# A change to a kernel

A Trainium2 kernel in raw Bass. Each change is traced through the code before it is run; then its result is given, and at the end why.

## The inputs

From the reference program:

~~~python
D_MODEL = 1024
BATCH = 1
SEQ = 256
DEPTH = 1
N_MIXERS = 4
EPS = 1e-6
CONV_WIDTH = 31
HGRN_EXPAND = 128
HGRN_HEADS = D_MODEL // HGRN_EXPAND
HGRN_CHUNK = 64
POOL_WINDOWS = (2, 4, 8, 16)
POOL_GROUPS = len(POOL_WINDOWS)
POOL_DIM = D_MODEL // POOL_GROUPS
SB_HEADS = 16
SB_HEAD_DIM = D_MODEL // SB_HEADS
SB_BLOCK = 128
MOE_GROUPS = 4
MOE_EXPERTS_PER_GROUP = 8
MOE_EXPERTS = MOE_GROUPS * MOE_EXPERTS_PER_GROUP
MOE_TOP_K = 2
MOE_HIDDEN = D_MODEL // 2
MOE_BLOCK = 128
DEPTH_2 = 2
N_A = DEPTH_2 // 2
N_B = DEPTH_2 - N_A
H_A = 16
NOPE_A = 64
ROPE_A = 32
V_A = 64
Q_LORA = 768
KV_LORA = 256
WIDTH_A = H_A * V_A
QBLOCK = 128
H_B = 16
HD_B = 64
WIDTH_B = H_B * HD_B
MOBA_BLOCK = 256
MOBA_TOPK = 3
QCHUNK = 8
THETA = 10000.0
LN_EPS = 1e-5
RMS_EPS = 1e-6
ALPHA = (2 * DEPTH_2) ** 0.25
BETA = (8 * DEPTH_2) ** (-0.25)
_drawn_inputs = setup_inputs
def setup_inputs(seed=0):
    out = dict(first_inputs(seed))
    for name, value in second_inputs(seed + 1).items():
        if name != "x":
            out[name + "_2"] = value
    return out
def setup_inputs(seed=0):
    import zlib
    import numpy as np
    out = dict(_drawn_inputs(seed))
    spreads = {}
    factors = {'ada_b': 3.007,
     'norm_mix_g': 5.403,
     'conv_b_in': 8.0,
     'conv_b_dw': 7.356,
     'conv_ln_g': 4.909,
     'conv_ln_b': 6.692,
     'moe_b_rg': 8.0,
     'moe_b_re': 8.0,
     'mla_q_norm_2': 8.0,
     'mla_kv_norm_2': 8.0}
    for name, (base, spread) in spreads.items():
        noise = np.random.default_rng([zlib.crc32(name.encode()), seed]).standard_normal(out[name].shape)
        drawn = base * np.exp(spread * noise) if base else spread * noise
        out[name] = __import__('jax').numpy.asarray(drawn.astype(out[name].dtype))
    for name, factor in factors.items():
        out[name] = (out[name] * factor).astype(out[name].dtype)
    return out
~~~

## The kernel

This version passes the check below. Parts that the changes do not touch are left out, as marked.

~~~python
from contextlib import ExitStack
import numpy as np
import concourse.bass as bass
from concourse import mybir
ALU = mybir.AluOpType
ACT = mybir.ActivationFunctionType
F32 = mybir.dt.float32
I32 = mybir.dt.int32
AX = mybir.AxisListType
P = 128
T = 256
NT = T // P
D = 1024
KD = D // P
TAPS = 31
EXPERTS = 32
# ... lines 17 to 21 left out
SLOTS_A = 2 * T
# ... lines 23 to 30 left out
NOPE, ROPE = 64, 32
QK = NOPE + ROPE
HD = 64
# ... lines 34 to 36 left out
SCALE_B = HD ** -0.5
SLOT = 4096
RING = 9
RING_C = 7
# ... lines 41 to 47 stand in the diff
GATES_AT = 13
C_IDENT, C_ONES = 0, P
R_STRICT, R_IOTA = 0, P
R_IOTA32 = R_IOTA
R_IOTA2 = P + SLOTS_A
R_COLS = 2 * P + SLOTS_A
# ... lines 54 to 59 left out
COL = {}
_at = 0
for _name, _n in VECTORS:
    COL[_name] = _at
    _at += _n
PAR = _at
def two_blocks(nc, A, out):
    with ExitStack() as ctx:
        def sb(name, shape, dt=F32):
            return ctx.enter_context(nc.sbuf_tensor(name, shape, dt))
        sems = {}
        def sem(name):
            if name not in sems:
                sems[name] = ctx.enter_context(nc.semaphore(name))
            return sems[name]
        R0 = RING * SLOT
        R = R0 + KD * T
        arena = sb("arena", [P, R + 13312])
        consts = sb("consts", [P, 2 * P])
        par = sb("par", [P, PAR])
        mod = sb("mod", [P, 48])
# ... lines 81 to 83 left out
        ps = [ctx.enter_context(nc.psum_tensor(f"bank{i}", [P, 512], F32)) for i in range(8)]
        def area(off, k, n):
            return arena[:, off:off + k * n].rearrange("p (k n) -> p k n", k=k)
        ident = consts[:, C_IDENT:C_IDENT + P]
        ones = consts[:, C_ONES:C_ONES + P]
        def col(name, j=0):
            return par[:, COL[name] + j:COL[name] + j + 1]
        a1, a2 = der[:, 8:16], der[:, 16:24]
        own = der[:, 28:40].rearrange("p (b q) -> p b q", b=BODY)
        eps6, eps5 = der[:, 24:25], der[:, 25:26]
        xT = area(R0, KD, T)
        sq = area(R + 2048, KD, T)
        h = area(R + 4096, KD, T)
        u = area(R + 6144, KD, TAPS - 1 + T)
        y = area(R + 8432, KD, T)
        sg = area(R + 10480, 4, T)
        diag = area(R + 11504, DIAGS, P)
        cact = area(R + 13040, KD, 32)
        ada_rows = arena[:, R + 12528:R + 13040]
        std = arena[:, R + 6144:R + 6144 + T]
        scaled = area(R, KD, T)
        h2 = area(R + 4608, KD, T)
        h2_tok = area(R + 6656, NT, D)
        small = arena[:, R + 9216:R + 10240]
        sel = area(R + 10240, NT, SLOTS_A)
        rc = arena[:, R + 12528:R + 12528 + R_COLS]
        wr = arena[:, R + 8704:R + 8704 + KD * CHOICES].rearrange("p (k n) -> p k n", k=KD)
        logit_rows = small[0:CHOICES, 640:640 + T]
        xg = area(R, KD, PADDED)
        xw = [area(R + 4608 + b * KD * WIN, KD, WIN) for b in range(BODY)]
        weighted = [area(R + 6144 + b * NT * P, NT, P) for b in range(BODY)]
        silu_g = arena[0:WIN, R + 6912:R + 6912 + HIDDEN]
        hid = arena[0:WIN, R + 7424:R + 7424 + HIDDEN]
        turned_e = [arena[:, R + 10240 + b * 512:R + 10752 + b * 512] for b in range(BODY)]
# ... lines 118 to 142 left out
        stats = area(R + 12312, NT, 20)
        def slot(s, k=KD, n=512):
            return arena[:, s * SLOT:s * SLOT + k * n].rearrange("p (k n) -> p k n", k=k)
        use, fills, reads = {}, [0] * 8, [0] * 8
        def plan(name, b, readers=1, counted=1):
            use[name] = (b, fills[b], reads[b], reads[b] + readers)
# ... lines 149 to 169 stand in the diff
            for half in range(2):
                plan(("h2tok", t, half), 2 * t + half)
        plan("rank", 4, 1)
        for j in range(KD):
            plan(("gather", j), j % 4)
# ... lines 175 to 220 left out
        def may_fill(pe, name):
            b, _, before, _ = use[name]
            if before:
                pe.wait_ge(sem(f"bank{b}_read"), before)
            return ps[b]
        def filled(eng, name):
            b, n, _, _ = use[name]
            eng.wait_ge(sem(f"bank{b}_full"), n + 1)
            return ps[b]
        def full(name):
            return sem(f"bank{use[name][0]}_full")
        def read(name):
            return sem(f"bank{use[name][0]}_read")
        def moved(eng, name):
            b, _, _, after = use[name]
            eng.wait_ge(sem(f"bank{b}_read"), after)
        def partly_moved(eng, name, n):
            b, _, before, _ = use[name]
            eng.wait_ge(sem(f"bank{b}_read"), before + n)
        def whole(s, n=SLOT):
            return arena[:, s * SLOT:s * SLOT + n]
        chunks = []
        def chunk(name, s, parts, last):
            chunks.append((name, s, parts, last))
        order = [("ada", i) for i in range(4)] + [("glu", i) for i in range(4)] \
            + [("ada", i) for i in range(4, 12)] + [("proj1", 0), ("proj1", 1)]
# ... lines 247 to 253 stand in the diff
                chunk((kind, n), s, [(whole(s), A["w_conv_out"][n])], ("proj1", 4 * n + 3))
        CHUNKS_A = len(chunks)
        assert CHUNKS_A % RING == 0
        def next_c():
            return (RING_C - 1 + len(chunks) - CHUNKS_A) % RING_C
# ... lines 259 to 272 left out
        for kind, w in (("kv", A["w_kv"]), ("in", A["w_in_b"])):
# ... lines 274 to 283 left out
        landed, place, count = {}, {}, [0] * RING
# ... lines 285 to 292 left out
        def arrived(eng, name):
            eng.wait_ge(sem(f"slot{place[name]}"), landed[name])
            return place[name]
# ... lines 296 to 303 left out
            eng.wait_ge(sem("table_ready"), 1)
            most = eng.value_load(table[0:1, EXPERTS:EXPERTS + 1], min_val=0, max_val=T)
            return most > WIN
        S_P1, S_P2, S_W1, S_W2 = 1000, 1002, 1004, 1006
# ... lines 308 to 314 stand in the diff
                    sp.dma_start(dst, src).then_inc(sem(f"slot{s}"), 16)
# ... lines 316 to 322 stand in the diff
                sp.dma_start(whole(s), src).then_inc(sem(f"slot{s}"), 16)
            for e in range(BODY):
                for m in range(3):
                    filled(sp, chunks[CHUNKS_A - RING + 3 * e + m][3])
                    load_matrix(e, e, m)
            with sp.Fori(0, LOOPS - 1) as it:
                for b in range(BODY):
                    sp.wait_ge(gu_full, it * BODY + (b + 1))
                    load_matrix(it * BODY + (BODY + b), b, 0)
                    load_matrix(it * BODY + (BODY + b), b, 1)
                    sp.wait_ge(y_full, it * BODY + (b + 1))
                    load_matrix(it * BODY + (BODY + b), b, 2)
            for b in range(PEELED):
                e = LOOPS * BODY + b
                sp.wait_ge(gu_full, e - BODY + 1)
                load_matrix(e, b, 0)
                load_matrix(e, b, 1)
                sp.wait_ge(y_full, e - BODY + 1)
                load_matrix(e, b, 2)
            with sp.If(overflow(sp)):
                sp.wait_ge(y_full, EXPERTS)
                with sp.Fori(0, EXPERTS) as e:
                    sp.wait_ge(sem("over_done"), e * 3 + 1)
# ... lines 346 to 348 left out
                sp.wait_ge(sem("over_done"), 3 * EXPERTS + 1)
            for i in range(CHUNKS_A, len(chunks)):
# ... lines 351 to 354 left out
                elif s == RING_C - 1:
                    sp.wait_ge(gu_full, LOOPS * BODY)
                elif s < 3 * PEELED:
                    e = LOOPS * BODY + s // 3
                    sp.wait_ge(gu_full if s % 3 < 2 else y_full, e + 1)
                load(i)
            sp.wait_ge(sem("turned"), 2 * KD)
# ... lines 362 to 365 left out
            for t in range(NT):
                for side, lo, hi in (("left", 0, SPLIT), ("right", SPLIT, D)):
                    sp.wait_ge(sem(f"out_{side}"), t + 1)
                    sp.dma_start(out[0, t * P:(t + 1) * P, lo:hi], x_rows[:, t, lo:hi]) \
                        .then_inc(sem("out_done"), 16)
            sp.wait_ge(sem("out_done"), 16 * 2 * NT)
        @block.gpsimd
        def _(pool):
# ... lines 374 to 381 stand in the diff
                                       ALU.mult, ALU.add).then_inc(sem("diag_ready"), 1)
                    made += 1
            pool.wait_ge(sem("diag_used"), made)
            pool.memset(y_e, 0.0).then_inc(sem("zeros_ready"), 1)
# ... lines 386 to 389 left out
            def window(e, r, b, ready):
                place = e if r == 0 else e + (4 + EXPERTS * r)
# ... lines 392 to 394 left out
                at = pool.value_load(table[0:1, bass.ds(place, 1)], min_val=0, max_val=SLOTS_A)
# ... lines 396 to 401 left out
                pool.tensor_copy(xw[b], xg[:, :, bass.ds(at, WIN)]).then_inc(ready, 1)
# ... lines 403 to 409 left out
            pool.sem_inc(sem("over_done"), 1)
# ... lines 411 to 451 left out
            for t in range(NT):
# ... lines 453 to 457 left out
                pool.tensor_tensor(x, x, affine[:, 2, SPLIT:D], ALU.mult).then_inc(sem("right_step"), 1)
                pool.wait_ge(sem("right_step"), 2 * t + 2)
                pool.tensor_tensor(x, x, affine[:, 3, SPLIT:D], ALU.add).then_inc(sem("out_right"), 1)
        @block.scalar
        def _(act):
            act.dma_start(par[:, :], A["vectors"]).then_inc(sem("par_in"), 16)
            act.dma_start(consts[:, :], A["k_base"]).then_inc(sem("consts_in"), 16)
            act.dma_start(brow[:, :], A["router_bias"]).then_inc(sem("router_in"), 16)
            def norm_std(name, n, eps):
                bank = filled(act, name)
                to = std if name in ("ms1", "var1", "ms2") else std2
                act.activation(to, bank[:, 0:T], ACT.Sqrt, bias=eps, scale=1.0 / n).then_inc(read(name), 1)
            act.wait_ge(sem("par_in"), 16)
            act.activation(cact[:, :, :], par[:, COL["c"]:COL["c"] + 8].unsqueeze(2).broadcast_to((P, KD, 32)),
                           ACT.Silu).then_inc(sem("c_ready"), 1)
# ... lines 473 to 511 stand in the diff
                    .then_inc(sem("act_ready"), 1)
            for j in range(KD):
                moved(act, ("proj1", j))
                act.activation(sq[:, j, :], xT[:, j, :], ACT.Square).then_inc(sem("squared2"), 1)
                if j == 0:
                    act.dma_start(rc, A["k_route"]).then_inc(sem("route_in"), 16)
# ... lines 518 to 523 left out
                    .then_inc(sem("h2_ready"), 1)
            for t in range(NT):
                for half in range(2):
                    name = ("h2tok", t, half)
# ... lines 528 to 533 stand in the diff
            act.activation(small[:, 88:90], small[:, 88:90], ACT.Exp).then_inc(sem("pair_exp"), 1)
            for j in range(0, KD, 2):
                bank = filled(act, ("gather", j))
                act.activation(xg[:, j, 0:SLOTS_A], bank[:, :], ACT.Copy).then_inc(read(("gather", j)), 1)
            def silu(full_sem, n, done):
                act.wait_ge(full_sem, n)
                act.activation(silu_g, GU_BANK[WIN:2 * WIN, :], ACT.Silu).then_inc(done, 1)
            def move_turned(full_sem, n, b, done):
                act.wait_ge(full_sem, n)
                act.activation(turned_e[b], T_BANK[:, :], ACT.Copy).then_inc(done, 1)
# ... lines 544 to 559 left out
            for j in range(KD):
                moved(act, ("acc", j // 2))
                act.activation(sq2[:, j, :], xT[:, j, :], ACT.Square).then_inc(sem("squared3"), 1)
            act.dma_start(ac, A["k_mla"]).then_inc(sem("mla_in"), 16)
            act.dma_start(arena[:, R + 12352:R + 12352 + KD * ROPE], A["w_rope"][0]).then_inc(sem("wrope_in"), 16)
# ... lines 565 to 596 left out
            def attention(layer):
                for i in range(HEADS + 2):
                    if i == GATES_AT:
                        for half in range(2):
                            name = ("gates", layer, half)
                            bank = filled(act, name)
                            to = gate[:, 4 + 2 * half:6 + 2 * half, :].rearrange("p j n -> p (j n)")
                            act.activation(to, bank[:, :], ACT.Silu).then_inc(read(name), 1)
                    if i < HEADS:
                        b = i % 4
                        moved(act, ("s", layer, i))
                        act.activation(prob[:, b, 0:P], prob[:, b, 0:P], ACT.Exp, bias=smin[:, b, 0:1],
                                       scale=-1.0, accum_out=ssum[:, b, 0:1]).then_inc(sem("exp_done"), 1)
                        act.activation(prob[:, b, P:3 * P], prob[:, b, P:3 * P], ACT.Exp, bias=smin[:, b, 1:2],
                                       scale=-1.0, accum_out=ssum[:, b, 1:2]).then_inc(sem("exp_done"), 1)
# ... lines 612 to 623 left out
            def turned_back(t):
                name = ("back", t, 0)
                bank = filled(act, name)
                for j in range(KD // 2):
                    act.activation(xT[:, j, t * P:(t + 1) * P], bank[:, j * P:(j + 1) * P], ACT.Identity,
                                   bias=col("ln_b_2", j), scale=col("ln_g_2", j)).then_inc(read(name), 1)
# ... lines 630 to 634 left out
            for n in range(2):
                for j in range(KD):
# ... lines 637 to 640 left out
                    act.activation(raw_b[:, j, :], bank[:, 0:T], ACT.Copy).then_inc(read(name), 1)
                for w in range(4):
                    name = ("gate", 1, w) if n else ("v2", w // 2, w % 2)
                    bank = filled(act, name)
                    if n:
                        act.activation(gate[:, w, :], bank[:, 0:T], ACT.Silu).then_inc(read(name), 1)
                    else:
                        act.activation(v[:, w // 2, (w % 2) * 512:(w % 2 + 1) * 512], bank[:, :], ACT.Copy) \
                            .then_inc(read(name), 1)
# ... lines 650 to 652 left out
        def _(pe):
            pe.sem_inc(t_full, C_T)
            pe.wait_ge(sem("consts_in"), 16)
            def total(name, src, tiles, ready):
                bank = may_fill(pe, name)
                for k in range(tiles):
                    ready(k)
                    mm = pe.matmul(bank[:, 0:T], ones, src[:, k, :], start=(k == 0), stop=(k == tiles - 1))
                mm.then_inc(full(name), 1)
            def project(name, w, lo, m, rhs, k0=0, n=T, at=0, part=0, tiles=KD, done=True, ready=None):
                bank = ps[use[name][0]]
                for k in range(tiles):
                    if ready:
                        ready(k)
                    mm = pe.matmul(bank[part:part + m, at:at + n], w[:, k, lo:lo + m], rhs[:, k0 + k, :],
# ... lines 668 to 721 stand in the diff
                    may_fill(pe, ("proj1", j))
                    project(("proj1", j), w, (j % 4) * P, P, h,
                            ready=(lambda k: pe.wait_ge(sem("act_ready"), k + 1)) if j == 0 else None)
            total("ms2", sq, KD, lambda k: pe.wait_ge(sem("squared2"), k + 1))
# ... lines 726 to 733 left out
            mm.then_inc(full("logit_rows"), 1)
            def token_major(t, half):
# ... lines 736 to 739 left out
                mm.then_inc(full(name), 1)
# ... lines 741 to 743 left out
            for t in range(NT):
                mm = pe.transpose(bank[:, t * 64:t * 64 + CHOICES], logit_rows[:, t * P:(t + 1) * P],
                                  ident[0:CHOICES, 0:CHOICES])
            mm.then_inc(full("logit"), 1)
# ... lines 748 to 758 stand in the diff
            bank = may_fill(pe, "rank")
            strict = rc[:, R_STRICT:R_STRICT + P]
            picked = small[:, 384:448].rearrange("p (t e) -> p t e", t=NT)
            pe.matmul(bank[:, 0:32], strict, picked[:, 0, :], start=True, stop=True)
            pe.matmul(bank[:, 32:64], ones, picked[:, 0, :], start=True, stop=False)
            pe.matmul(bank[:, 32:64], strict, picked[:, 1, :], start=False, stop=True)
# ... lines 765 to 770 stand in the diff
                for t in range(NT):
                    pe.wait_ge(sem("sel_ready"), t + 1)
                    moved(pe, ("h2tok", t, j // 4))
                    mm = pe.matmul(bank[:, :], h2_tok[:, t, j * P:(j + 1) * P], sel[:, t, :],
                                   start=(t == 0), stop=(t == NT - 1))
                mm.then_inc(full(name), 1)
# ... lines 777 to 793 left out
            def down(b, w):
                for f in range(KF):
                    for half in range(2):
                        mm = pe.matmul(Y_BANK[half * WIN:(half + 1) * WIN, :], hid_t[b][:, f, :],
                                       w[:, f, half * 512:(half + 1) * 512], start=(f == 0), stop=(f == KF - 1),
                                       skip_group_check=True)
# ... lines 800 to 857 left out
            for n in range(2):
                w = slot(arrived(pe, ("cq", n)))
                for j in range(4 * n, 4 * n + 4):
                    may_fill(pe, ("cq", j))
                    project(("cq", j), w, (j % 4) * P, P, xT,
                            ready=(lambda k: pe.wait_ge(sem("x_normed"), k + 1)) if j == 0 else None)
# ... lines 864 to 917 left out
            def attention(layer, q_of, k_of, ready, w):
                for i in range(HEADS + 3):
# ... lines 920 to 937 left out
                    if i >= 3:
                        n = i - 3
                        name = ("o", layer, n // 2)
                        at = HD * (n % 2)
# ... lines 942 to 996 left out
            for n, kind in enumerate(("kv", "in")):
                for j in range(KD):
# ... lines 999 to 1001 left out
                    project(("raw", n, j), w, (j % 4) * P, P, xT,
                            ready=layer_ready if n == j == 0 else None)
# ... lines 1004 to 1029 left out
        def _(dve):
            steps = [0]
            def then(ins):
                steps[0] += 1
                ins.then_inc(sem("vector_step"), 1)
                dve.wait_ge(sem("vector_step"), steps[0])
# ... lines 1036 to 1043 left out
            def rstd_of(name):
                return inverse(name, ps[use[name][0]][:, T:2 * T])
            dve.memset(eps6, EPS).then_inc(sem("eps_ready"), 1)
            dve.memset(eps5, LN_EPS).then_inc(sem("eps_ready"), 1)
# ... lines 1048 to 1113 stand in the diff
                dve.scalar_tensor_tensor(out=y[:, j, :], in0=bank[:, 0:T], scalar=-1.0 / D, in1=y[:, j, :],
                                         op0=ALU.mult, op1=ALU.add).then_inc(sem("centred1"), 1)
            dve.wait_ge(sem("centred1"), KD)
            rstd = rstd_of("var1")
# ... lines 1118 to 1123 stand in the diff
                                         in1=xT[:, j, :], op0=ALU.mult, op1=ALU.add) \
                    .then_inc(read(("proj1", j)), 1)
            rstd = rstd_of("ms2")
            for j in range(KD):
# ... lines 1128 to 1136 left out
            dve.tensor_copy(logit_rows, bank[0:CHOICES, 0:T]).then_inc(read("logit_rows"), 1)
# ... lines 1138 to 1140 left out
            dve.tensor_copy(logit, bank[:, 0:128].rearrange("p (t e) -> p t e", t=NT)[:, :, 0:CHOICES]) \
                .then_inc(read("logit"), 1)
            moved(dve, "logit")
            gmax, m1, m2, mn = small[:, 72:74], small[:, 74:76], small[:, 76:78], small[:, 78:80]
            def first_max(values, n, most, flags, cand, picked):
                then(dve.tensor_reduce(most, values, AX.X, ALU.max))
                then(dve.tensor_tensor(flags, values, wide(most, n), ALU.is_equal))
                for t in range(NT):
                    ins = dve.scalar_tensor_tensor(out=cand[:, t, :], in0=flags[:, t, :], scalar=-64.0,
                                                   in1=iota32[:, 0:n], op0=ALU.mult, op1=ALU.add)
                    if t < NT - 1:
                        ins.then_inc(sem("first_half"), 1)
                        first[0] += 1
                then(ins)
                dve.wait_ge(sem("first_half"), first[0])
                then(dve.tensor_reduce(mn, cand, AX.X, ALU.min))
                then(dve.tensor_tensor(picked, cand, wide(mn, n), ALU.is_equal))
            first = [0]
# ... lines 1159 to 1170 left out
            first_max(em, EXPERTS, m1, flags, cand, oh1)
            then(dve.scalar_tensor_tensor(out=em.rearrange("p t e -> p (t e)"),
                                          in0=oh1.rearrange("p t e -> p (t e)"), scalar=-3 * BIG,
                                          in1=em.rearrange("p t e -> p (t e)"), op0=ALU.mult, op1=ALU.add))
# ... lines 1175 to 1180 stand in the diff
            then(dve.tensor_reduce(gsum, tmp(80, NT, 4), AX.X, ALU.add))
            then(dve.reciprocal(gp, gsum))
            dve.wait_ge(sem("pair_exp"), 1)
            then(dve.tensor_scalar(es, small[:, 88:90], 1.0, None, ALU.add))
# ... lines 1185 to 1194 left out
            dve.tensor_tensor(pos, bank[:, 0:64].rearrange("p (t e) -> p t e", t=NT),
                              start.unsqueeze(1).broadcast_to((P, NT, EXPERTS)), ALU.add).then_inc(read("rank"), 1)
# ... lines 1197 to 1200 left out
            dve.tensor_reduce(small[:, S_P2:S_P2 + 2], flags, AX.X, ALU.add).then_inc(sem("slots_known"), 1)
# ... lines 1202 to 1261 left out
            rstd = rstd_of("ms3")
# ... lines 1263 to 1299 left out
            for g in range(HEADS // 4):
# ... lines 1301 to 1310 left out
                for c in range(4):
                    part = slice(ROPE * c, ROPE * (c + 1))
                    ins = dve.tensor_tensor(qh[NOPE:QK, 4 * g + c, :], q[part], turn[part], ALU.add)
                ins.then_inc(sem("q_ready"), 1)
            mask = ac[:, A_MASK:A_MASK + T]
            def attention(layer, scale):
                for i in range(HEADS + 4):
                    if i < HEADS:
# ... lines 1319 to 1323 left out
                        dve.tensor_tensor_reduce(out=prob[:, b, 0:P], in0=bank[:, 0:P], in1=mask[:, P:T],
                                                 scale=-scale, scalar=3e38, op0=ALU.add, op1=ALU.min,
                                                 accum_out=smin[:, b, 0:1]).then_inc(sem("scores_part"), 1)
                        dve.wait_ge(sem("scores_part"), HEADS * layer + i + 1)
                        dve.tensor_tensor_reduce(out=prob[:, b, P:3 * P], in0=bank[:, P:3 * P], in1=mask,
                                                 scale=-scale, scalar=3e38, op0=ALU.add, op1=ALU.min,
# ... lines 1330 to 1376 left out
            for t in range(NT):
                name = ("back", t, 1)
                bank = filled(dve, name)
                for j in range(KD // 2):
                    dve.tensor_scalar(xT[:, 4 + j, t * P:(t + 1) * P], bank[:, j * P:(j + 1) * P],
                                      col("ln_g_2", 4 + j), col("ln_b_2", 4 + j), ALU.mult, ALU.add) \
                        .then_inc(read(name), 1)
            dve.wait_ge(sem("moba_in"), 16)
            half_hd = HD // 2
            for n in range(2):
                for j in range(KD):
# ... lines 1388 to 1390 left out
                    for lo in range(0, P, half_hd):
                        to = lo + half_hd if lo % HD == 0 else lo - half_hd
                        ins = dve.tensor_tensor(turned[to:to + half_hd, j, :], bank[lo:lo + half_hd, 0:T],
                                                ac[lo:lo + half_hd, A_SIN:A_SIN + T], ALU.mult)
                        if lo < P - half_hd:
                            steps[0] += 1
                            ins.then_inc(sem("vector_step"), 1)
                    ins.then_inc(read(name), 1)
# ... lines 1399 to 1401 left out
                    to = qb if n else kb
# ... lines 1403 to 1405 left out
            out_norm(1)
def tiles(w, n):
    k = w.shape[0] // P
    return w.reshape(k, P, w.shape[1] // n, n).transpose(2, 1, 0, 3).reshape(-1, P, k * n)
# ... lines 1410 to 1422 stand in the diff
        "w_rope": tiles(mla[:, D:D + ROPE], ROPE),
        "w_gate_a": tiles(mla[:, D + ROPE:], 512),
        "w_ukv": tiles(a["mla_w_ukv_2"][0], 2048),
        "w_uq": tiles(a["mla_w_uq_2"][0], 384),
# ... lines 1427 to 1460 left out
def kernel(**inputs):
# ... lines 1462 to 1464 left out
    arrays, A = {}, {}
# ... lines 1466 to 1468 left out
    for name, a in given.items():
        arrays[f"in_{name}"] = a
        A[name] = nc.dram_tensor(f"in_{name}", a.shape, mybir.dt.from_np(a.dtype), kind="ExternalInput").ap()
# ... lines 1472 to 1475 left out
~~~

## The check

Each version is built for the chip and then run in the instruction-level simulator with its race detector on. The run must end, and the outputs must be finite and agree with the reference within bounds. A version can fail by a data race, a semaphore race, a deadlock, NaN or inf, wrong values, a read of memory that it has not written, or a refusal by the build. The simulator fills memory that was never written with NaN and refuses most reads of bytes that still belong to an earlier tile.

## Change 1, to the kernel above

~~~diff
--- before.py
+++ after.py
@@ -41,7 +41,9 @@
 BODY = 3
 LOOPS = EXPERTS // BODY
 PEELED = EXPERTS - LOOPS * BODY
-PE_TAPS = 7
+PE_TAPS = (7, 7, 7, 7, 8, 8, 8, 8)
+LAST = KD - 1
+PE_ORDER = (0, 1, 2, 3, 4, LAST, 5, 6)
 DIAGS = 8
 SPLIT = 640
 ROWS_AT = 13
@@ -149,21 +151,25 @@
             fills[b] += counted
             reads[b] += readers
         plan("ms1", 7)
-        plan(("ada", 0), 6)
-        plan(("mod", 0), 5)
+        for i in range(4):
+            plan(("ada", i), 4 + i % 2)
+            plan(("mod", i), 6)
         for j in range(KD):
             plan(("glu_a", j), 2 * (j % 2))
             plan(("glu_g", j), 2 * (j % 2) + 1)
         for pair in range(KD // 2):
             plan(("conv", pair), 4 + pair % 2, readers=2, counted=0)
-        for g in (1, 2):
-            plan(("ada", g), 5 + g)
-            plan(("mod", g), g - 1)
-        plan("mean1", 6, readers=0)
-        plan("var1", 7)
+        plan("late", 7)
+        for i, b in ((4, 6), (6, 0), (8, 1)):
+            plan(("ada", i), b)
+            plan(("mod", i), b)
+        plan("mean1", 4, readers=0)
+        plan("var1", 5)
         for j in range(KD):
             plan(("proj1", j), j % 4)
         plan("ms2", 7)
+        plan(("ada", 10), 6)
+        plan(("mod", 10), 6)
         plan("logit_rows", 4)
         plan("logit", 5)
         for t in range(NT):
@@ -247,7 +253,7 @@
         for i, (kind, n) in enumerate(order):
             s = i % RING
             if kind == "ada":
-                chunk((kind, n), s, [(whole(s), A["w_ada"][n])], ("ada", n // 4))
+                chunk((kind, n), s, [(whole(s), A["w_ada"][n])], ("ada", n if n < 4 else n - n % 2))
             elif kind == "glu":
                 chunk((kind, n), s, [(whole(s), A["w_glu"][n])], ("glu_g", 2 * n + 1))
             else:
@@ -308,7 +314,6 @@
         block = ctx.enter_context(nc.Block())
         @block.sync
         def _(sp):
-            sp.dma_start(arena[:, R0:R], A["x_columns"]).then_inc(sem("x_in"), 16)
             def load(i):
                 _, s, parts, _ = chunks[i]
                 for dst, src in parts:
@@ -316,7 +321,16 @@
             for i in range(CHUNKS_A):
                 if i >= RING:
                     filled(sp, chunks[i - RING][3])
-                load(i)
+                if chunks[i][0] == ("ada", 3):
+                    half = SLOT // 2
+                    s = chunks[i][1]
+                    sp.dma_start(whole(s, half), A["w_ada"][3][:, 0:half]).then_inc(sem("ada_half"), 16)
+                    sp.dma_start(arena[:, s * SLOT + half:(s + 1) * SLOT], A["w_ada"][3][:, half:SLOT]) \
+                        .then_inc(sem(f"slot{s}"), 16)
+                else:
+                    load(i)
+                if chunks[i][0] == ("ada", 1):
+                    sp.dma_start(arena[:, R0:R], A["x_columns"]).then_inc(sem("x_in"), 16)
             def load_matrix(e, b, m):
                 s = 3 * b + m
                 src = expert_w[m][bass.ds(e, 1)].rearrange("e p n -> p (e n)")
@@ -374,8 +388,8 @@
             pool.wait_ge(sem("consts_in"), 16)
             pool.wait_ge(sem("par_in"), 16)
             made = 0
-            for j in range(KD):
-                for w in range(PE_TAPS):
+            for j in PE_ORDER:
+                for w in range(PE_TAPS[j]):
                     if made >= DIAGS:
                         pool.wait_ge(sem("diag_used"), made - DIAGS + 1)
                     pool.tensor_scalar(diag[:, made % DIAGS, :], ident, col("conv_w_dw", w * KD + j), 0.0,
@@ -473,39 +487,50 @@
             act.wait_ge(sem("x_in"), 16)
             for j in range(KD):
                 act.activation(sq[:, j, :], xT[:, j, :], ACT.Square).then_inc(sem("squared0"), 1)
+            def ada_row(i, at, n):
+                bank = filled(act, ("ada", i))
+                act.activation(ada_rows[:, at * P:(at + n) * P], bank[:, 0:n * P], ACT.Copy) \
+                    .then_inc(read(("ada", i)), 1)
+            ada_row(0, 0, 1)
             act.wait_ge(sem("eps_ready"), 2)
             norm_std("ms1", D, eps6)
-            moved(act, ("mod", 0))
-            for j in range(KD):
-                act.wait_ge(sem("h_scaled"), j + 1)
-                act.activation(h[:, j, :], h[:, j, :], ACT.Identity, bias=mod[:, j:j + 1]) \
-                    .then_inc(sem("h_ready"), 1)
+            for i in (1, 2):
+                ada_row(i, i, 1)
+            for i in range(4):
+                if i == 3:
+                    ada_row(3, 3, 1)
+                act.wait_ge(sem("a1_ready"), i + 1)
+                act.activation(h[:, 2 * i, :], h[:, 2 * i, :], ACT.Identity, bias=mod[:, 2 * i:2 * i + 1],
+                               scale=a1[:, 2 * i:2 * i + 1]).then_inc(sem("h_even"), 1)
             def sigmoid(j):
                 bank = filled(act, ("glu_g", j))
                 if j >= 4:
                     moved(act, ("glu_a", j - 4))
                 act.activation(sg[:, j % 4, :], bank[:, 0:T], ACT.Sigmoid, bias=col("conv_b_in", KD + j)) \
                     .then_inc(read(("glu_g", j)), 1)
-            def convolved(pair):
-                act.wait_ge(sem("conv_done"), 2 * pair + 2)
-                bank = ps[use[("conv", pair)][0]]
-                for c in range(2):
-                    j = 2 * pair + c
-                    act.activation(y[:, j, :], bank[:, c * T:(c + 1) * T], ACT.Identity, bias=col("conv_b_dw", j)) \
-                        .then_inc(read(("conv", pair)), 1)
-            for j in range(5):
+            def convolved(j):
+                act.wait_ge(sem("conv_full"), j + 1)
+                bank = ps[use[("conv", j // 2)][0]]
+                act.activation(y[:, j, :], bank[:, (j % 2) * T:(j % 2 + 1) * T], ACT.Copy) \
+                    .then_inc(read(("conv", j // 2)), 1)
+            for j in range(4):
                 sigmoid(j)
-            convolved(0)
-            sigmoid(5)
-            sigmoid(6)
-            convolved(1)
-            sigmoid(7)
-            convolved(2)
-            convolved(3)
+            for j in range(4):
+                convolved(j)
+                sigmoid(j + 4)
+            convolved(4)
+            ada_row(4, 0, 2)
+            bank = filled(act, "late")
+            act.activation(y[:, LAST, :], bank[:, 0:T], ACT.Copy).then_inc(read("late"), 1)
+            ada_row(6, 2, 2)
+            convolved(5)
+            convolved(6)
             for j in range(KD):
                 act.wait_ge(sem("centred1"), j + 1)
                 act.activation(sq[:, j, :], y[:, j, :], ACT.Square).then_inc(sem("squared1"), 1)
             norm_std("var1", D, eps6)
+            filled(act, ("mod", 4))
+            ada_row(8, 0, 2)
             for j in range(KD):
                 act.wait_ge(sem("normed1"), j + 1)
                 act.activation(h[:, j, :], y[:, j, :], ACT.Silu, bias=col("conv_ln_b", j)) \
@@ -528,6 +553,8 @@
                     bank = filled(act, name)
                     act.activation(h2_tok[:, t, half * 512:(half + 1) * 512], bank[:, :], ACT.Copy) \
                         .then_inc(read(name), 1)
+            filled(act, ("mod", 6))
+            ada_row(10, 2, 2)
             act.wait_ge(sem("group_shifted"), 1)
             act.activation(small[:, 80:88], small[:, 80:88], ACT.Exp).then_inc(sem("group_exp"), 1)
             act.wait_ge(sem("pair_shifted"), 1)
@@ -668,54 +695,81 @@
                                    start=(k == 0), stop=(k == tiles - 1))
                 if done:
                     mm.then_inc(full(name), 1)
-            total("ms1", sq, KD, lambda k: pe.wait_ge(sem("squared0"), k + 1))
-            def ada(g):
+            def ada(first, n):
                 pe.wait_ge(sem("c_ready"), 1)
-                bank = may_fill(pe, ("ada", g))
-                for i in range(4):
-                    w = slot(arrived(pe, ("ada", 4 * g + i)))
+                bank = may_fill(pe, ("ada", first))
+                for i in range(n):
+                    if first == 3:
+                        pe.wait_ge(sem("ada_half"), 16)
+                        w = slot(place["ada", 3])
+                    else:
+                        w = slot(arrived(pe, ("ada", first + i)))
                     for k in range(KD):
+                        if first == 3 and k == KD // 2:
+                            arrived(pe, ("ada", 3))
                         for c in range(4):
                             mm = pe.matmul(bank[32 * c:32 * c + 32, i * P:(i + 1) * P], cact[:, k, :],
                                            w[:, k, c * P:(c + 1) * P], start=(k == 0), stop=(k == KD - 1),
                                            skip_group_check=True)
-                mm.then_inc(full(("ada", g)), 1)
-            def ada_columns(g):
-                bank = may_fill(pe, ("mod", g))
-                moved(pe, ("ada", g))
-                for i in range(4):
-                    mm = pe.transpose(bank[:, i * P:(i + 1) * P], ada_rows[:, i * P:(i + 1) * P], ident)
-                mm.then_inc(full(("mod", g)), 1)
-            ada(0)
-            ada_columns(0)
+                mm.then_inc(full(("ada", first)), 1)
+            def ada_columns(first, at, n, to):
+                bank = may_fill(pe, ("mod", first))
+                moved(pe, ("ada", first))
+                for i in range(n):
+                    mm = pe.transpose(bank[:, to + i * P:to + (i + 1) * P],
+                                      ada_rows[:, (at + i) * P:(at + i + 1) * P], ident)
+                mm.then_inc(full(("mod", first)), 1)
+            ada(0, 1)
+            ada(1, 1)
+            ada_columns(0, 0, 1, 0)
+            total("ms1", sq, KD, lambda k: pe.wait_ge(sem("squared0"), k + 1))
+            ada(2, 1)
+            ada_columns(1, 1, 1, 0)
+            ada_columns(2, 2, 1, 0)
+            ada(3, 1)
+            ada_columns(3, 3, 1, 0)
             def glu(j):
                 w = slot(arrived(pe, ("glu", j // 2)))
                 may_fill(pe, ("glu_a", j))
                 project(("glu_a", j), w, (j % 2) * P, P, h,
-                        ready=(lambda k: pe.wait_ge(sem("h_ready"), k + 1)) if j == 0 else None)
+                        ready=(lambda k: pe.wait_ge(sem("h_odd" if k % 2 else "h_even"), k // 2 + 1))
+                        if j == 0 else None)
                 may_fill(pe, ("glu_g", j))
                 project(("glu_g", j), w, 256 + (j % 2) * P, P, h)
+            made = [0]
             def convolve(j):
-                bank = may_fill(pe, ("conv", j // 2))
+                n = PE_TAPS[j]
+                if j == LAST:
+                    to = may_fill(pe, "late")[:, 0:T]
+                else:
+                    to = ps[use[("conv", j // 2)][0]][:, (j % 2) * T:(j % 2 + 1) * T]
+                    pe.wait_ge(sem("chain_odd" if j % 2 else "chain_even"), j // 2 + 1)
                 pe.wait_ge(sem("u_edge"), 1)
                 moved(pe, ("glu_a", j))
-                for w in range(PE_TAPS):
-                    made = j * PE_TAPS + w
-                    pe.wait_ge(sem("diag_ready"), made + 1)
-                    mm = pe.matmul(bank[:, (j % 2) * T:(j % 2 + 1) * T], diag[:, made % DIAGS, :],
-                                   u[:, j, w:w + T], start=(w == 0), stop=(w == PE_TAPS - 1))
+                for w in range(n):
+                    pe.wait_ge(sem("diag_ready"), made[0] + 1)
+                    mm = pe.matmul(to, diag[:, made[0] % DIAGS, :], u[:, j, w:w + T],
+                                   start=(j == LAST and w == 0), stop=(w == n - 1), skip_group_check=True)
                     mm.then_inc(sem("diag_used"), 1)
-            glu(0)
-            for j in range(1, KD + 1):
-                if j < KD:
-                    glu(j)
-                convolve(j - 1)
-            ada(1)
-            ada(2)
-            ada_columns(1)
-            ada_columns(2)
+                    made[0] += 1
+                pe.sem_inc(full("late") if j == LAST else sem("conv_full"), 1)
+            for j in range(4):
+                glu(j)
+            for j in range(4):
+                convolve(j)
+                glu(4 + j)
+            convolve(4)
+            ada(4, 2)
+            convolve(LAST)
+            ada_columns(4, 0, 2, 2 * P)
+            ada(6, 2)
+            convolve(5)
+            ada_columns(6, 2, 2, 2 * P)
+            convolve(6)
             total("mean1", y, KD, lambda k: moved(pe, ("conv", k // 2)))
             total("var1", sq, KD, lambda k: pe.wait_ge(sem("squared1"), k + 1))
+            ada(8, 2)
+            ada_columns(8, 0, 2, 2 * P)
             for n in range(2):
                 w = slot(arrived(pe, ("proj1", n)))
                 for j in range(4 * n, 4 * n + 4):
@@ -748,11 +802,13 @@
             token_major(0, 1)
             token_major(1, 0)
             token_major(1, 1)
+            ada(10, 2)
+            ada_columns(10, 2, 2, 2 * P)
             def open_sums(n):
                 pe.wait_ge(sem(f"bank{4 + n}_read"), BEFORE_EXPERTS[4 + n])
                 pe.matmul(ACC[n][:, :], ones[0:1, :], y_e[0:1, :], start=True, stop=False, skip_group_check=True)
             pe.wait_ge(sem("zeros_ready"), 1)
-            for n in (2, 3, 1):
+            for n in (3, 1):
                 open_sums(n)
             pe.wait_ge(sem("chosen"), 1)
             pe.wait_ge(sem("route_in"), 16)
@@ -765,6 +821,7 @@
             pe.matmul(bank[:, 64:96], ones, picked[:, 0, :], start=True, stop=False)
             pe.matmul(bank[:, 64:96], ones, picked[:, 1, :], start=False, stop=True).then_inc(full("rank"), 1)
             open_sums(0)
+            open_sums(2)
             for j in range(KD):
                 name = ("gather", j)
                 bank = may_fill(pe, name)
@@ -1048,66 +1105,75 @@
             rstd = rstd_of("ms1")
             dve.memset(u[:, :, 0:TAPS - 1], 0.0).then_inc(sem("u_edge"), 1)
             dve.wait_ge(sem("par_in"), 16)
-            def ada_row(g):
-                bank = filled(dve, ("ada", g))
-                dve.tensor_copy(ada_rows, bank[:, :]).then_inc(read(("ada", g)), 1)
-            def modulation(g):
-                bank = filled(dve, ("mod", g))
-                dve.tensor_tensor(mod[:, 16 * g:16 * g + 16].rearrange("p (i c) -> p i c", i=4),
-                                  bank[:, :].rearrange("p (i c n) -> p i c n", i=4, c=4)[:, :, :, 0],
-                                  par[:, 16 * g:16 * g + 16].rearrange("p (i c) -> p i c", i=4),
-                                  ALU.add).then_inc(read(("mod", g)), 1)
-                moved(dve, ("mod", g))
-            ada_row(0)
-            modulation(0)
-            then(dve.scalar_tensor_tensor(out=a1, in0=mod[:, 8:16], scalar=1.0,
-                                          in1=par[:, COL["norm_mix_g"]:COL["norm_mix_g"] + 8],
-                                          op0=ALU.add, op1=ALU.mult))
             dve.wait_ge(sem("x_in"), 16)
             for j in range(KD):
-                dve.scalar_tensor_tensor(out=h[:, j, :], in0=xT[:, j, :], scalar=a1[:, j:j + 1], in1=rstd,
-                                         op0=ALU.mult, op1=ALU.mult).then_inc(sem("h_scaled"), 1)
+                dve.tensor_tensor(h[:, j, :], xT[:, j, :], rstd, ALU.mult).then_inc(sem("x_scaled"), 1)
+            def by_side(a, i):
+                return a[:, 0:16].rearrange("p (s j) -> p s j", s=2)[:, :, 2 * i:2 * i + 2]
+            for i in range(4):
+                bank = filled(dve, ("mod", i))
+                dve.tensor_tensor(by_side(mod, i),
+                                  bank[:, 0:P].rearrange("p (s j n) -> p s j n", s=2, j=2)[:, :, :, 0],
+                                  by_side(par, i), ALU.add).then_inc(read(("mod", i)), 1)
+                moved(dve, ("mod", i))
+                at = slice(2 * i, 2 * i + 2)
+                dve.scalar_tensor_tensor(out=a1[:, at], in0=mod[:, 8 + 2 * i:10 + 2 * i], scalar=1.0,
+                                         in1=par[:, COL["norm_mix_g"] + 2 * i:COL["norm_mix_g"] + 2 * i + 2],
+                                         op0=ALU.add, op1=ALU.mult).then_inc(sem("a1_ready"), 1)
+                dve.wait_ge(sem("a1_ready"), i + 1)
+                dve.wait_ge(sem("x_scaled"), KD)
+                j = 2 * i + 1
+                dve.tensor_scalar(h[:, j, :], h[:, j, :], a1[:, j:j + 1], mod[:, j:j + 1], ALU.mult, ALU.add) \
+                    .then_inc(sem("h_odd"), 1)
+            def modulation(i):
+                bank = filled(dve, ("mod", i))
+                dve.tensor_tensor(mod[:, 4 * i:4 * i + 8],
+                                  bank[:, 2 * P:4 * P].rearrange("p (c n) -> p c n", c=8)[:, :, 0],
+                                  par[:, 4 * i:4 * i + 8], ALU.add).then_inc(read(("mod", i)), 1)
+                moved(dve, ("mod", i))
             def merge_glu(j):
                 bank = filled(dve, ("glu_a", j))
                 moved(dve, ("glu_g", j))
                 dve.scalar_tensor_tensor(out=u[:, j, TAPS - 1:], in0=bank[:, 0:T], scalar=col("conv_b_in", j),
                                          in1=sg[:, j % 4, :], op0=ALU.add, op1=ALU.mult) \
                     .then_inc(read(("glu_a", j)), 1)
-            taps = TAPS - PE_TAPS
-            def tap(pair, first_tap, last_tap):
-                bank = ps[use[("conv", pair)][0]]
-                for w in range(first_tap, last_tap):
-                    for c in range(2):
-                        j = 2 * pair + c
-                        if w == 0:
-                            moved(dve, ("glu_a", j))
-                            dve.wait_ge(sem("diag_used"), PE_TAPS * (2 * pair + 2))
-                        else:
-                            dve.wait_ge(sem("tap_done"), pair * 2 * (taps - 1) + 2 * (w - 1) + c + 1)
-                        done = sem("conv_done") if w == taps - 1 else sem("tap_done")
-                        to = bank[:, c * T:(c + 1) * T]
-                        dve.scalar_tensor_tensor(out=to, in0=u[:, j, PE_TAPS + w:PE_TAPS + w + T],
-                                                 scalar=col("conv_w_dw", (PE_TAPS + w) * KD + j), in1=to,
-                                                 op0=ALU.mult, op1=ALU.add).then_inc(done, 1)
+            def half_bank(j):
+                return ps[use[("conv", j // 2)][0]][:, (j % 2) * T:(j % 2 + 1) * T]
+            taps_done = [0, 0]
+            def tap(j, i):
+                to, w, side = half_bank(j), PE_TAPS[j] + i, j % 2
+                done = sem("tap_odd" if side else "tap_even")
+                if i == 0:
+                    moved(dve, ("glu_a", j))
+                    if j >= 4:
+                        partly_moved(dve, ("conv", j // 2 - 2), side + 1)
+                    ins = dve.tensor_scalar(to, u[:, j, w:w + T], col("conv_w_dw", w * KD + j), col("conv_b_dw", j),
+                                            ALU.mult, ALU.add)
+                else:
+                    dve.wait_ge(done, taps_done[side])
+                    ins = dve.scalar_tensor_tensor(out=to, in0=u[:, j, w:w + T], scalar=col("conv_w_dw", w * KD + j),
+                                                   in1=to, op0=ALU.mult, op1=ALU.add)
+                if w == TAPS - 1:
+                    ins.then_inc(sem("chain_odd" if side else "chain_even"), 1)
+                else:
+                    ins.then_inc(done, 1)
+                    taps_done[side] += 1
+            FIRST_TAPS = 12
             dve.wait_ge(sem("u_edge"), 1)
-            merge_glu(0)
-            merge_glu(1)
-            for pair in range(KD // 2):
-                if pair < KD // 2 - 1:
-                    merge_glu(2 * pair + 2)
-                    tap(pair, 0, taps // 2)
-                    merge_glu(2 * pair + 3)
-                    tap(pair, taps // 2, taps)
-                else:
-                    tap(pair, 0, taps * 2 // 3)
-                    ada_row(1)
-                    tap(pair, taps * 2 // 3, taps)
-            modulation(1)
-            ada_row(2)
-            modulation(2)
-            then(dve.scalar_tensor_tensor(out=a2, in0=mod[:, 32:40], scalar=1.0,
-                                          in1=par[:, COL["norm_ffn_g"]:COL["norm_ffn_g"] + 8],
-                                          op0=ALU.add, op1=ALU.mult))
+            for j in range(KD + 1):
+                if j < KD:
+                    merge_glu(j)
+                for i in range(FIRST_TAPS):
+                    if j < KD:
+                        tap(j, i)
+                    if j and PE_TAPS[j - 1] + FIRST_TAPS + i < TAPS:
+                        tap(j - 1, FIRST_TAPS + i)
+            moved(dve, "late")
+            dve.wait_ge(sem("chain_odd"), LAST // 2 + 1)
+            dve.tensor_tensor(y[:, LAST, :], half_bank(LAST), y[:, LAST, :], ALU.add) \
+                .then_inc(read(("conv", LAST // 2)), 1)
+            modulation(4)
+            modulation(6)
             bank = filled(dve, "mean1")
             for j in range(KD):
                 moved(dve, ("conv", j // 2))
@@ -1118,6 +1184,10 @@
             for j in range(KD):
                 dve.scalar_tensor_tensor(out=y[:, j, :], in0=y[:, j, :], scalar=col("conv_ln_g", j), in1=rstd,
                                          op0=ALU.mult, op1=ALU.mult).then_inc(sem("normed1"), 1)
+            modulation(8)
+            then(dve.scalar_tensor_tensor(out=a2, in0=mod[:, 32:40], scalar=1.0,
+                                          in1=par[:, COL["norm_ffn_g"]:COL["norm_ffn_g"] + 8],
+                                          op0=ALU.add, op1=ALU.mult))
             for j in range(KD):
                 bank = filled(dve, ("proj1", j))
                 dve.scalar_tensor_tensor(out=xT[:, j, :], in0=bank[:, 0:T], scalar=mod[:, 16 + j:17 + j],
@@ -1175,6 +1245,7 @@
             first_max(em, EXPERTS, m2, flags, cand, oh2)
             dve.tensor_tensor(picked, oh1, oh2, ALU.add).then_inc(sem("chosen"), 1)
             dve.tensor_tensor(small[:, 88:90], m2, m1, ALU.subtract).then_inc(sem("pair_shifted"), 1)
+            modulation(10)
             dve.wait_ge(sem("group_exp"), 1)
             gsum, gp, es, w1, w2 = (small[:, 520:522], small[:, 522:524], small[:, 524:526],
                                     small[:, S_W1:S_W1 + 2], small[:, S_W2:S_W2 + 2])
@@ -1410,13 +1481,16 @@
 def laid_out(a):
     vectors = [a[name].reshape(-1, P).T for name, _ in VECTORS]
     glu = a["conv_w_in"][0].reshape(D, 2, 4, 256).transpose(0, 2, 1, 3).reshape(D, 2 * D)
+    ada = a["ada_w"][0]
+    sides = ada[:, 0:2 * D].reshape(D, 2, 4, 2 * P).transpose(0, 2, 1, 3).reshape(D, 2 * D)
+    ada = np.concatenate([sides, ada[:, 2 * D:]], 1)
     mla = a["mla_w_in_2"][0]
     out = {
         "x_columns": tiles(a["x"][0].T, T)[0],
         "vectors": np.concatenate(vectors, 1),
         "router_bias": np.concatenate([a["moe_b_rg"], a["moe_b_re"]], 1),
         "w_router": tiles(np.concatenate([a["moe_w_rg"][0], a["moe_w_re"][0]], 1), CHOICES),
-        "w_ada": tiles(a["ada_w"][0], 512),
+        "w_ada": tiles(ada, 512),
         "w_glu": tiles(glu, 512),
         "w_conv_out": tiles(a["conv_w_out"][0], 512),
         "w_cq": tiles(mla[:, 0:D], 512),
~~~

### Trace

1. Hunks in the order of the diff.
- Constants: `PE_TAPS` becomes a tuple (7 for j 0..3, 8 for j 4..7); `LAST`=7 and `PE_ORDER` are added.
- Plans: ada 0..3 go to banks 4,5,4,5; mod 0..3 to bank 6; `late` to 7; ada/mod 4, 6, 8, 10 to banks 6, 0, 1, 6; mean1 to 4; var1 to 5.
- Chunk release for ada: names 0..3, then even names.
- Sync queue: x load moved behind ada 1; ada 3 split in two halves, with `ada_half`.
- Pool: diag order follows `PE_ORDER`.
- Scalar: ada rows copied here; h even tiles; `convolved(j)`; the `late` copy.
- Tensor: small ada groups; convolve with `start` false except for LAST; `conv_full`, `late`; ada 8 and 10 moved; `open_sums(2)` later.
- Vector: h odd tiles, by-side modulation, chains `tap(j, i)` that begin the bank, final merge for j=7, later modulations.
- Host: columns of the ada weight regrouped by side.

2. Host layout against the modulation. `sides` orders columns as (4, 2, 256), so chunk i holds shift tiles 2i, 2i+1 and then scale tiles 2i, 2i+1. The group uses c 0..3 on quadrants 32c. After the transpose, column 32c holds tile c, and `p (s j n)` with s=2, j=2 has n=32. `by_side(mod, i)` targets mod 2i, 2i+1 and 8+2i, 9+2i. These agree.

3. Split load of ada 3. `half` = 2048 floats = 4 tiles of 512, and `k == KD // 2` is 4, where `arrived` waits for the slot semaphore. The slot counts one 16-step increment, as `load` would for a single part. The first half has its own semaphore. k=0..3 reads only the first 2048 floats, so the split closes.

4. Do the rows in `ada_rows` get overwritten early? Rows 0..3 sit at 128-column places 0..3. `ada_row(4, 0, 2)` writes places 0 and 1, last read by the transposes for mod 0 and 1. Convolution 4 lies long after those in tensor order, and `convolved(4)` waits `conv_full` ≥ 5. `ada_row(8,0,2)` is preceded by `filled(act, ("mod", 4))`, and `ada_row(10,2,2)` by `filled(act, ("mod", 6))`. Closed.

5. Diag counts. Order 0,1,2,3,4,7,5,6 with 7·4+8·4 = 60 diags. The tensor queue convolves 0..4, LAST, 5, 6 with `made[0]` running to 60, in the same order as Pool. First reuse: diag 8 waits `diag_used` ≥ 1. Closed.

6. Chain counts. j=0: taps i=0..23 map to w=7..30. With FIRST_TAPS=12, i=0..11 run in trip 0 and i=12..23 in trip 1. For j=4, PE_TAPS=8: i=0..22, and the guard 8+12+i<31 allows i≤10, ending at w=30. For j=7 the ending runs in trip 8. `chain_even` reaches 4 after j=6, `chain_odd` 4 after j=7, which matches `LAST // 2 + 1`. `tap_even` is incremented only by the even chain, and each tap after a chain's first waits for the current total. Closed.

7. Can the chain's first write to bank 4 meet an ada access? The first tap waits `moved(dve, ("glu_a", 0))`, which is the vector queue's own merge, after glu 0. Glu 0 needs all eight h tiles, those need a1 of i=3, hence mod 3, hence transposes issued after ada 0..3 and their copies. Ordered.

8. What do the convolution matmuls add onto? The vector engine writes the half bank first: `dve.tensor_scalar(to, ...)` with tap and bias, then further taps. The tensor engine follows with `start=(j == LAST and w == 0)`, false for j=0..6. The Trainium skill's PSUM page says a matmul without the first flag adds only where the written bit is set and overwrites where it is clear, and that vector writes do not change the bits. So the bits left in banks 4 and 5 decide.

9. Bits in bank 4 before convolve(0). Earlier tensor writers are ada(0,1) and ada(2,1). In both, i is 0 only, so the output is `bank[32 * c:32 * c + 32, 0:128]`, with `start=(k == 0)`. The flag clears the bits of the whole 2 KiB bank on quadrant c, and the matmuls then set columns 0..127. After c=0..3, columns 0..127 are set on all 128 partitions and 128..511 are clear. Bank 5 after ada(1,1) and ada(3,1) is the same. Could something else set them? ms1 is in bank 7, mod in 6, glu in 0..3; the printed tensor code before convolve(0) has no other write to banks 4 or 5.

10. Run convolve(0): w=0 writes bank 4 columns 0..255. Columns 0..127 accumulate on the chain. Columns 128..255 have clear bits, so the product of tap 0 replaces the sum of taps 7..30 plus bias; w=1..6 then add. The result holds seven taps and no bias for tokens 128..255. Convolve(1) covers columns 256..511, all clear: channel tile 1 loses its 24 vector taps for every token. Tiles 2 and 3 in bank 5 repeat this. From j=4 the bits of all 512 columns are set by the earlier convolutions, so tiles 4..6 accumulate correctly. LAST uses bank 7 with start true, and its chain is merged by a vector add. All values stay finite: the overwritten data is a valid product.

11. Second concern, bank sharing. In trip j=2 the vector engine runs `tap(1, 12..23)` on the odd half of bank 4, while the tensor queue, released by `chain_even` ≥ 1, runs convolve(0) on the even half of bank 4. No wait orders these. The scalar engine's `convolved(0)` may also read bank 4 then. The PSUM page calls two engines in one bank and quadrant a collision, disjoint columns included. The bytes do not overlap, so a detector working by bytes stays silent; one working by bank would report it. The old code kept pairs apart through `diag_used` and `conv_done`.

12. Does `conv_full` prove completion? `pe.sem_inc(full("late") if j == LAST else sem("conv_full"), 1)` is a separate instruction after the last matmul, whose own increment goes to `diag_used`. The same page warns that a sequencer increment on a trailing nop does not mark a matmul's completion. Whether the builder's `sem_inc` drains is not printed, so this stays a possible race only.

13. Remaining places. `open_sums(2)` moves behind rank and waits its bank's `BEFORE_EXPERTS` value, which covers the ada 10 and mod 10 readers in bank 6. ada(10) is released by the h2tok reads of earlier plans. `modulation(10)` precedes the `group_exp` wait on the vector queue, while the scalar engine does `ada_row(10, 2, 2)` before that exponential. No cycle appears.

14. Weighing. The lost vector taps follow from fixed tensor order on every schedule and change half of tile 0 and all of tiles 1..3, a large part of the convolution. The bank conflict of step 11 and the increment of step 12 depend on what the detector or builder counts. The forecast is finite but wrong values, with a bank conflict report as the main alternative.

Verdict before the run: it gives wrong values (chance of passing: 10 in 100).

### Result

The version failed with a data race.

~~~text
PsumBankConflict: PSUM bank conflict (core 0): DVE READ(bank4) and the earlier PE WRITE(bank4) both use PSUM bank 4, partitions 0-31, and nothing orders them: the earlier instruction is PE instruction #207 and engine DVE is only synchronized with PE instructions through #188.
Prior Instruction I-1670 :  PE Matmult wait:S[diag_ready]>=3 out=[dt.float32@bank4_set:[[512, 128], [1, 256]]] in=[dt.float32@arena_set+45058:[[52224, 128], [1, 256]], dt.float32@arena_set+50672:[[52224, 128], [1, 128]]] start_tensor_calc=False stop_tensor_calc=False tile_size=(128, 128) tile_position=(0, 0)  update:S[diag_used]++1
Current Instruction I-4411 : DVE TensorScalarPtr wait:S[tap_odd]>=12 out=[dt.float32@bank4_set+256:[[512, 128], [1, 256]]] in=[dt.float32@arena_set+45361:[[52224, 128], [1, 256]], dt.float32@par_set+313:[[408, 128], [1, 1]], dt.float32@bank4_set+256:[[512, 128], [1, 256]]] op0=AluOpType.mult reverse0=False op1=AluOpType.add reverse1=False apply_transpose=False is_tensor_scalar_addr=False is_scalar_tensor_tensor=True is_tensor_tensor_scan=False negate_second_output=False  update:S[tap_odd]++1
~~~

## Trying a fix

Step 11 found it: PE #207, tap 2 of `convolve(0)`, writes bank 4 columns 0-255 beside DVE's `tap_odd` 12 read of columns 256-511. Separate parity banks cure it. Steps 9, 10 and 12 are mended too, and ada 10's use of `cact` and `ada_rows` inside `rc`.

~~~diff
--- before.py
+++ after.py
@@ -158,7 +158,9 @@
             plan(("glu_a", j), 2 * (j % 2))
             plan(("glu_g", j), 2 * (j % 2) + 1)
-        for pair in range(KD // 2):
-            plan(("conv", pair), 4 + pair % 2, readers=2, counted=0)
-        plan("late", 7)
+        for j in range(KD):
+            plan(("conv", j), 4 + j % 2, counted=0)
+        plan("late", 7, counted=0)
+        def diags_through(j):
+            return sum(PE_TAPS[k] for k in PE_ORDER[:PE_ORDER.index(j) + 1])
         for i, b in ((4, 6), (6, 0), (8, 1)):
             plan(("ada", i), b)
@@ -510,8 +512,8 @@
                     .then_inc(read(("glu_g", j)), 1)
             def convolved(j):
-                act.wait_ge(sem("conv_full"), j + 1)
-                bank = ps[use[("conv", j // 2)][0]]
-                act.activation(y[:, j, :], bank[:, (j % 2) * T:(j % 2 + 1) * T], ACT.Copy) \
-                    .then_inc(read(("conv", j // 2)), 1)
+                act.wait_ge(sem("diag_used"), diags_through(j))
+                bank = ps[use[("conv", j)][0]]
+                act.activation(y[:, j, :], bank[:, 0:T], ACT.Copy) \
+                    .then_inc(read(("conv", j)), 1)
             for j in range(4):
                 sigmoid(j)
@@ -521,5 +523,6 @@
             convolved(4)
             ada_row(4, 0, 2)
-            bank = filled(act, "late")
+            act.wait_ge(sem("diag_used"), diags_through(LAST))
+            bank = ps[use["late"][0]]
             act.activation(y[:, LAST, :], bank[:, 0:T], ACT.Copy).then_inc(read("late"), 1)
             ada_row(6, 2, 2)
@@ -532,4 +535,6 @@
             filled(act, ("mod", 4))
             ada_row(8, 0, 2)
+            filled(act, ("mod", 6))
+            ada_row(10, 2, 2)
             for j in range(KD):
                 act.wait_ge(sem("normed1"), j + 1)
@@ -554,6 +559,4 @@
                     act.activation(h2_tok[:, t, half * 512:(half + 1) * 512], bank[:, :], ACT.Copy) \
                         .then_inc(read(name), 1)
-            filled(act, ("mod", 6))
-            ada_row(10, 2, 2)
             act.wait_ge(sem("group_shifted"), 1)
             act.activation(small[:, 80:88], small[:, 80:88], ACT.Exp).then_inc(sem("group_exp"), 1)
@@ -729,4 +732,6 @@
             ada(3, 1)
             ada_columns(3, 3, 1, 0)
+            for b in (4, 5):
+                pe.matmul(ps[b][:, 0:T], ident, consts[:, :], start=True, stop=True, skip_group_check=True)
             def glu(j):
                 w = slot(arrived(pe, ("glu", j // 2)))
@@ -743,5 +748,5 @@
                     to = may_fill(pe, "late")[:, 0:T]
                 else:
-                    to = ps[use[("conv", j // 2)][0]][:, (j % 2) * T:(j % 2 + 1) * T]
+                    to = ps[use[("conv", j)][0]][:, 0:T]
                     pe.wait_ge(sem("chain_odd" if j % 2 else "chain_even"), j // 2 + 1)
                 pe.wait_ge(sem("u_edge"), 1)
@@ -753,5 +758,4 @@
                     mm.then_inc(sem("diag_used"), 1)
                     made[0] += 1
-                pe.sem_inc(full("late") if j == LAST else sem("conv_full"), 1)
             for j in range(4):
                 glu(j)
@@ -767,8 +771,10 @@
             ada_columns(6, 2, 2, 2 * P)
             convolve(6)
-            total("mean1", y, KD, lambda k: moved(pe, ("conv", k // 2)))
+            total("mean1", y, KD, lambda k: moved(pe, ("conv", k)))
             total("var1", sq, KD, lambda k: pe.wait_ge(sem("squared1"), k + 1))
             ada(8, 2)
             ada_columns(8, 0, 2, 2 * P)
+            ada(10, 2)
+            ada_columns(10, 2, 2, 2 * P)
             for n in range(2):
                 w = slot(arrived(pe, ("proj1", n)))
@@ -803,6 +809,4 @@
             token_major(1, 0)
             token_major(1, 1)
-            ada(10, 2)
-            ada_columns(10, 2, 2, 2 * P)
             def open_sums(n):
                 pe.wait_ge(sem(f"bank{4 + n}_read"), BEFORE_EXPERTS[4 + n])
@@ -1139,5 +1143,5 @@
                     .then_inc(read(("glu_a", j)), 1)
             def half_bank(j):
-                return ps[use[("conv", j // 2)][0]][:, (j % 2) * T:(j % 2 + 1) * T]
+                return ps[use[("conv", j)][0]][:, 0:T]
             taps_done = [0, 0]
             def tap(j, i):
@@ -1146,6 +1150,6 @@
                 if i == 0:
                     moved(dve, ("glu_a", j))
-                    if j >= 4:
-                        partly_moved(dve, ("conv", j // 2 - 2), side + 1)
+                    if j >= 2:
+                        moved(dve, ("conv", j - 2))
                     ins = dve.tensor_scalar(to, u[:, j, w:w + T], col("conv_w_dw", w * KD + j), col("conv_b_dw", j),
                                             ALU.mult, ALU.add)
@@ -1172,10 +1176,10 @@
             dve.wait_ge(sem("chain_odd"), LAST // 2 + 1)
             dve.tensor_tensor(y[:, LAST, :], half_bank(LAST), y[:, LAST, :], ALU.add) \
-                .then_inc(read(("conv", LAST // 2)), 1)
+                .then_inc(read(("conv", LAST)), 1)
             modulation(4)
             modulation(6)
             bank = filled(dve, "mean1")
             for j in range(KD):
-                moved(dve, ("conv", j // 2))
+                moved(dve, ("conv", j))
                 dve.scalar_tensor_tensor(out=y[:, j, :], in0=bank[:, 0:T], scalar=-1.0 / D, in1=y[:, j, :],
                                          op0=ALU.mult, op1=ALU.add).then_inc(sem("centred1"), 1)
~~~

Adjacent chains now use different banks, and chain `j` waits for the copy of `j - 2`. Opening matmuls set columns 0-255 before any chain. `diag_used` marks matmul completion. Ada 10 now precedes the `rc` load through the `proj1` waits. Reader totals per bank stay four, and tracing the queues through trip 7 finds no cycle. The new waits could deadlock if miscounted; left-out expert counts and memory overlaps remain the larger risk. Chance of passing: 72 in 100.

The patched version passed the check.

The run confirms that the patched version builds, ends and agrees with the reference; it was not run on a chip. It cures the bank sharing. The opening matmuls, the `diag_used` waits and the earlier ada 10 were not tested alone. Given up: chain `j` waits for the copy of `j - 2`, not `j - 4`, and ada 10 loses its late place. "Reader totals per bank stay four" holds only for the convolution's readers: the ada plans add two each in banks 4 and 5.

## Why change 1 failed

The rule that decides is in the message and on the Trainium skill's PSUM page: two engines in one bank and quadrant collide even on disjoint columns, measured with wrong data and status 1004. Before the change the vector taps of a pair waited for `diag_used` 7·(2·pair + 2), which is all the matmuls of both tiles. A chip is exposed to that harm whenever the accesses overlap in time.

The trace in hindsight. Step 11 had the pair and left open whether the detector counts by bytes or by bank. Step 14 wrongly ranked the conflict report below wrong values. The check lists a data race without saying how it counts bank sharing; the message shows that the detector counts by bank.

The cleared bits of steps 8 to 10 are sound by the PSUM page, but no run showed them. Step 14 overstates their reach with "all of tiles 1..3": tile 2 takes columns 0..255 of bank 5, where 0..127 are set, so only its second half loses the taps, as in tile 0. The patched version sets columns 0..255 of banks 4 and 5 before any chain. It also replaces the `sem_inc` of step 12 by counts that the matmuls themselves raise.

Steps 4 and 13 closed wrongly. `rc` covers R+12528 to R+13296 (768 columns), over `ada_rows` and `cact`. Its load is issued in the `squared2` loop, before the late `ada(10, 2)` reads `cact`, and `ada_row(10, 2, 2)` then writes R+12784 to R+13040 inside `rc`. The printed areas show it; no run did. The patched version runs group 10 before `proj1`, whose reads the load waits for. Step 13 also names the wrong release for `ada(10, 2)`: the h2tok plans use banks 0..3 and come later in the plan, so `may_fill` waits only for the earlier mod and ada reads of bank 6.

To carry over. When a change lets one engine work on half a PSUM bank while another uses the other half, look for a wait between the engines by bank and quadrant, not by column. When a computation moves later, compare its scratch offsets with loads issued before its new place.
